# A change to a kernel

A Trainium2 kernel in Tile. Each change is traced through the code before it is run; then its result is given, and at the end why.

## The inputs

From the reference program:

~~~python
D_MODEL = 2048
BATCH = 1
SEQ = 256
DEPTH = 2
N_EVEN = (DEPTH + 1) // 2
N_ODD = DEPTH // 2
SSD_WIDTH = D_MODEL
SSD_HEAD_DIM = 64
SSD_HEADS = SSD_WIDTH // SSD_HEAD_DIM
SSD_GROUPS = 4
SSD_STATE = 128
SSD_CONV = 4
SSD_CHUNK = 256
SSD_CONV_DIM = SSD_WIDTH + 2 * SSD_GROUPS * SSD_STATE
ATT_HEADS = 16
ATT_HEAD_DIM = 128
ATT_WIDTH = ATT_HEADS * ATT_HEAD_DIM
MOBA_BLOCK = 256
MOBA_TOPK = 3
MOBA_Q_CHUNK = 64
ROPE_THETA = 500000.0
ROPE_DIM = ATT_HEAD_DIM // 4
_Z_END = SSD_WIDTH
_XBC_END = _Z_END + SSD_CONV_DIM
_DT_END = _XBC_END + SSD_HEADS
_Q_END = _DT_END + ATT_WIDTH
_K_END = _Q_END + ATT_WIDTH
_V_END = _K_END + ATT_WIDTH
IN0_WIDTH = _V_END + ATT_WIDTH
SPLITS0 = (_Z_END, _XBC_END, _DT_END, _Q_END, _K_END, _V_END)
MIX0_WIDTH = SSD_WIDTH + ATT_WIDTH
S5_WIDTH = D_MODEL
S5_GROUP = 16
S5_GROUPS = S5_WIDTH // S5_GROUP
S5_STATE = 64
S5_SCAN_CHUNK = 128
S5_C_STD = 0.5
DEEPNORM_ALPHA = (2 * DEPTH) ** 0.25
DEEPNORM_BETA = (8 * DEPTH) ** -0.25
~~~

The reference program's inputs, by name, type and shape:

~~~text
x: float32 [1, 256, 2048]
in0_w: float32 [1, 2048, 13344]
conv_w: float32 [1, 4, 3072]
conv_b: float32 [1, 3072]
dt_bias: float32 [1, 32]
a_log: float32 [1, 32]
ssd_d: float32 [1, 32]
ssd_norm_g: float32 [1, 2048]
out0_w: float32 [1, 4096, 2048]
in1_w: float32 [1, 2048, 4096]
s5_lam_re: float32 [1, 128, 64]
s5_lam_im: float32 [1, 128, 64]
s5_log_dt: float32 [1, 128]
s5_b_re: float32 [1, 128, 64, 16]
s5_b_im: float32 [1, 128, 64, 16]
s5_c_re: float32 [1, 128, 16, 64]
s5_c_im: float32 [1, 128, 16, 64]
s5_d: float32 [1, 2048]
glu_w: float32 [1, 2048, 4096]
out1_w: float32 [1, 2048, 2048]
ln_g: float32 [2, 2048]
ln_b: float32 [2, 2048]
~~~

## The kernel

This version passes the check below. Parts that the changes do not touch are left out, as marked.

~~~python
import math
from collections import deque
from contextlib import ExitStack
import numpy as np
import concourse.bass as bass
from concourse import mybir
F32 = mybir.dt.float32
F32R = mybir.dt.float32r
AF = mybir.ActivationFunctionType
OP = mybir.AluOpType
PSUM = bass.MemoryType.PSUM
DRAM = bass.MemoryType.DRAM
P = 128
S = 256
D = 2048
KT = D // P
UK = 2
# ... lines 18 to 24 stand in the diff
NEG = -1e30
SCALE = 128.0 ** -0.5
MAGIC = 12582912.0
PI_C1 = 6.28125
PI_C2 = float(np.float16(2 * math.pi - PI_C1))
PI_C3 = 2 * math.pi - PI_C1 - PI_C2
PI_LIM = 3.1415925
SLOT = np.array([[8 * (q // 4) + 4 * (q % 2) + 2 * ((q // 2 % 2) ^ h) + q // 2 % 2 for q in range(64)] for h in range(2)])
DUP = np.concatenate([SLOT[:, 4 * b : 4 * b + 4].reshape(-1) for b in range(16)])
GORDER = [16 * h + p + 8 * i for h in range(8) for p in range(8) for i in range(2)]
CONST = {}
PARAM = {}
def _fields(table, spec):
    at = 0
    for name, n in spec:
        table[name] = (at, at + n)
        at += n
    return at
NCONST = _fields(CONST, [("ident", 128), ("causal", 256), ("tril", 128), ("smask", 4),
                         ("kmask", 16), ("sgn", 2), ("rope", 256)])
NPARAM = _fields(PARAM, [("convw", 96), ("convb", 24), ("normg", 16), ("ln0g", 16), ("ln0b", 16),
                         ("ssdd", 32), ("dtb", 1), ("alog", 1), ("s5d", 64)])
def _constants():
    c = np.zeros((P, NCONST), np.float32)
    def put(name, a):
        lo, hi = CONST[name]
        c[: a.shape[0], lo:hi] = a.reshape(a.shape[0], -1)
    i = np.arange(P)
    put("ident", np.eye(P, dtype=np.float32))
    causal = np.zeros((P, 256), np.float32)
    causal[:, 128:] = np.where(i[None, :] <= i[:, None], 0.0, NEG)
    put("causal", causal)
    put("tril", (i[None, :] >= i[:, None]).astype(np.float32))
    put("smask", (i[:, None] % 4 == np.arange(4)[None, :]).astype(np.float32))
    put("kmask", ((i[:, None] // 4) % 16 == np.arange(16)[None, :]).astype(np.float32))
    sg = np.where(i < 64, -1.0, 1.0).astype(np.float32)
    put("sgn", np.stack([sg, -sg], 1))
    inv = np.float32(500000.0) ** (-(np.arange(16, dtype=np.float32) * np.float32(2.0) / np.float32(32)))
    ang = np.arange(S, dtype=np.float32)[:, None] * inv[None, :].astype(np.float32)
    cos, sin = np.cos(ang).astype(np.float32).T, np.sin(ang).astype(np.float32).T
    one, zero = np.ones_like(cos), np.zeros_like(cos)
    put("rope", np.concatenate([cos, one, cos, one, sin, zero, -sin, zero], 0))
    return c
def _chunk(w):
    k, n = w.shape
    return w.reshape(k // (UK * P), UK, P, n // 512, 512).transpose(3, 0, 2, 1, 4).reshape(-1, P, UK * 512)
def _chunk4(w):
    k, n = w.shape
    return w.reshape(k // (4 * P), 4, P, n // 256, 256).transpose(3, 0, 2, 1, 4).reshape(-1, P, UK * 512)
def _blocks(w0, w1):
    w0, w1 = (w.reshape(KT // 2, 2, P, 512) for w in (w0, w1))
    pairs = [[w0[:, 0], w1[:, 1]], [w0[:, 1], w1[:, 0]]]
    return np.stack([np.concatenate(p, 2) for p in pairs], 1).reshape(-1, P, UK * 512)
def _layout(inp):
    f = {k: np.asarray(v) for k, v in inp.items()}
    x = f["x"][0]
    a = {}
    a["consts"] = _constants()
    a["xt"] = np.ascontiguousarray(x.T.reshape(KT, P, S).transpose(1, 0, 2))
    a["xn"] = np.ascontiguousarray(x.reshape(2, P, 4, 512).transpose(2, 1, 0, 3))
    w = f["in0_w"][0]
    z, xs, b, c, dt = w[:, :2048], w[:, 2048:4096], w[:, 4096:4608], w[:, 4608:5120], w[:, 5120:5152]
    q, k, v, g = (w[:, 5152 + 2048 * i : 7200 + 2048 * i] for i in range(4))
    perm = np.concatenate([np.r_[0:16, 32:48, 16:32, 48:128] + 128 * h for h in range(16)])
    q, k = q[:, perm], k[:, perm]
    a["wdt"] = np.ascontiguousarray(dt.reshape(KT, P, 32).transpose(1, 0, 2))
    cols = [_chunk(b)] + [_chunk4(m) for m in (c, xs, z)]
    for h in range(4):
        cols += [(_chunk if i == 2 else _chunk4)(m[:, 512 * h : 512 * h + 512]) for i, m in enumerate((q, k, v, g))]
    a["wi0"] = np.concatenate(cols, 0)
    w = f["out0_w"][0].reshape(32, P, D)
    order = list(range(16, 28)) + list(range(16)) + list(range(28, 32))
    tail = list(range(16, 32)) + list(range(16))
    a["wo0"] = np.concatenate([_chunk(w[tail if c == 3 else order, :, 512 * c : 512 * c + 512].reshape(4096, 512)) for c in range(4)], 0)
    w = f["in1_w"][0]
    a["wi1"] = np.concatenate([_chunk(w[:, :512]), _chunk4(w[:, 512:2048]), _chunk(w[:, 2048:])], 0)
    gw = f["glu_w"][0]
    w = np.stack([gw[:, :1024].reshape(D, 4, 256), gw[:, 2048:3072].reshape(D, 4, 256)], 2)
    first = [0, 1, 2, 3, 4, 5, 8, 9, 10, 11, 12, 13, 6, 7, 14, 15]
    w = _chunk(w.reshape(D, 2048))
# ... lines 105 to 140 left out
def trunk(tc, io, out):
    nc = tc.nc
    V, A, G, T = nc.vector, nc.scalar, nc.gpsimd, nc.tensor
# ... lines 144 to 147 left out
    with ExitStack() as top:
        enter = top.enter_context
        cst = enter(tc.tile_pool(name="cst", bufs=1))
        slot = enter(tc.tile_pool(name="slot", bufs=1))
        st = enter(tc.tile_pool(name="st", bufs=4))
        main = enter(tc.tile_pool(name="main", bufs=1, space=PSUM))
# ... lines 154 to 178 left out
        line = {}
# ... lines 180 to 189 left out
        def split_high(n, raw, wh):
            with inline(A):
                ins = A.activation(wh, raw, AF.Copy)
# ... lines 193 to 195 left out
        def split(n, raw, wh, wl, high=None):
            high = high or split_high(n, raw, wh)
            with inline(V):
                low = V.tensor_tensor(wl, raw, wh.bitcast(F32), op=OP.subtract)
# ... lines 200 to 204 left out
        def split_to(i):
            while nsplit[0] <= min(i, len(units) - 1):
# ... lines 207 to 212 left out
                raw = st.tile([P, UK, 512], F32, tag="raw", name=nm("raw"))
                if n == 0:
                    wh = st.tile([P, UK, 512], F32R, tag="wh", name=nm("wh"))
                    wl = st.tile([P, UK, 512], F32R, tag="wl", name=nm("wl"))
                    for k in range(UK):
                        chained(nc.sync, nc.sync.dma_start, raw[:, k, :], units[n][:, k * 512 : k * 512 + 512])
                    for k in range(UK):
                        xpart(k)
                        chained(A, A.activation, wh[:, k, :], raw[:, k, :], AF.Copy)
                        chained(V, V.tensor_tensor, wl[:, k, :], raw[:, k, :], wh[:, k, :].bitcast(F32), op=OP.subtract)
# ... lines 223 to 229 left out
                lastraw[0] = f(nc.sync, nc.sync.dma_start, raw.rearrange("p k n -> p (k n)"), units[n])
                at = room.get(n, n)
                pool, th, tl = (keep[0], f"wh{at % 8}", f"wl{at % 8}") if at in keep[1] else (st, "wh", "wl")
                wh = pool.tile([P, UK, 512], F32R, tag=th, name=nm("wh"))
                wl = pool.tile([P, UK, 512], F32R, tag=tl, name=nm("wl"))
                split(n, raw, wh, wl)
        jobs = deque()
# ... lines 237 to 240 left out
        def run(job):
            with ExitStack() as pin:
                for ins in splits.get(min(unit[0] + 2, nsplit[0] - 1), ()):
                    pin.enter_context(tc.issue_after(ins.ins))
                job()
        def pump(left):
            n = -(-len(jobs) // max(left, 1))
            for _ in range(n):
                run(jobs.popleft())
            if back:
                goal[1] += len(back) / max(goal[0] - unit[0], 1)
            while back and goal[1] >= 1.0:
                run(back.popleft())
                goal[1] -= 1.0
        def drain():
            while jobs:
                run(jobs.popleft())
        def finish():
            while back:
                run(back.popleft())
# ... lines 261 to 263 left out
            return [main.tile([P, 512], F32, tag=f"m{turnno[0] % 2}{o}", name=nm("main")) for o in range(2)]
# ... lines 265 to 354 left out
        def product_apart(hl, nu, nk, after, mid=None, spare=None):
# ... lines 356 to 398 left out
        G.memset(wide.bitcast(F32), 0.0)
        G.memset(idle.bitcast(F32), 0.0)
# ... lines 401 to 415 left out
        with ExitStack() as l0:
            wk = l0.enter_context(tc.tile_pool(name="wk", bufs=1))
# ... lines 418 to 424 left out
            def xpiece(i):
                def go():
# ... lines 427 to 431 left out
                    f(V, V.tensor_tensor, xl[:, ks, :], xr, xh[:, ks, :].bitcast(F32), op=OP.subtract)
# ... lines 433 to 440 left out
            def xpart(k):
                xr = xr0[k]
                chained(A, A.activation, xh[:, k, :], xr, AF.Copy)
                chained(V, V.tensor_tensor, xl[:, k, :], xr, xh[:, k, :].bitcast(F32), op=OP.subtract)
# ... lines 445 to 450 left out
            def dt_mm():
# ... lines 452 to 455 left out
                V.tensor_tensor(wdp[:, :, 32:64], wdt, wdp[:, :, 0:32].bitcast(F32), op=OP.subtract)
# ... lines 457 to 464 left out
            def dt_jobs():
# ... lines 466 to 475 left out
                def soft2():
                    sx, na, e, r = h["d"]
                    u, w2, pl, dtv = h["e"]
                    G.tensor_tensor(u, e, r, op=OP.mult)
                    G.tensor_tensor(w2, u, u, op=OP.mult)
                    G.tensor_scalar(pl, w2, 1.0 / 17, None, op0=OP.mult)
                def series(k0, k1):
                    def go():
                        u, w2, pl, dtv = h["e"]
                        for k in range(k0, k1, -1):
                            G.tensor_scalar(pl, pl, 1.0 / (2 * k + 1), None, op0=OP.add)
                            G.tensor_tensor(pl, pl, w2 if k else u, op=OP.mult)
# ... lines 488 to 514 left out
            def conv_jobs(ps, ft, f0, acc):
# ... lines 516 to 525 left out
                jobs.extend([tap(f0 + o, p) for o, p in enumerate(ps)])
            def silu_job(dst, acc):
                jobs.append(lambda: A.activation(dst, acc, AF.Silu))
# ... lines 529 to 533 left out
            jobs.append(dt_mm)
# ... lines 535 to 538 left out
            for i in range(2):
                conv_jobs(product_pairs(xpair), 4, 2 * i, acc)
                if i == 0:
                    jobs.append(dts_todo.popleft())
# ... lines 543 to 558 left out
            ta = fmem[:, 2304:3072].rearrange("p (a n) -> p a n", a=3)
            tb = fmem[:, 3072:4096].rearrange("p (a n) -> p a n", a=4)
# ... lines 561 to 565 left out
            def trig_jobs():
                ex, th, kk = (ta[:, i, :] for i in range(3))
                sn, sh, co, t0 = (tb[:, i, :] for i in range(4))
# ... lines 569 to 574 left out
                def wrap():
# ... lines 576 to 578 left out
                    V.tensor_scalar(kk, kk, MAGIC, None, op0=OP.subtract)
# ... lines 580 to 595 left out
            def table_jobs():
                em, ex, th, lr = dtl[:, 0:192], ta[:, 0, 0:192], ta[:, 1, 0:192], ta[:, 2, 0:192]
                sn, sh, co, t0 = (tb[:, i, 0:192] for i in range(4))
# ... lines 599 to 601 left out
                def parts():
                    V.scalar_tensor_tensor(em, ex, 1.0, em, op0=OP.add, op1=OP.mult)
                    V.tensor_tensor(em, em, co, op=OP.mult)
                    V.tensor_tensor(em, em, sh, op=OP.subtract)
# ... lines 606 to 618 left out
                def weights():
                    V.tensor_tensor(th, th, em, op=OP.subtract)
# ... lines 621 to 626 left out
                def times(out, a, b, n):
# ... lines 628 to 630 left out
                    V.tensor_tensor(out[0], tp, tq, op=OP.subtract)
# ... lines 632 to 640 left out
                def q(i):
                    return [tb[:, 2 * (i // 2), 128 * (i % 2) + 64 * r : 128 * (i % 2) + 64 * r + 64] for r in range(2)]
                def qpower(i):
                    def go():
                        times(q(i), [m[:, 128:192] for m in (wr, wi)] if i == 3 else q(i + 1), [m[:, 128:192] for m in (lr, li)], 64)
                        if i % 2 == 0:
                            nc.gpsimd.dma_start(qd[i : i + 2].rearrange("s p x -> p s x"), tb[:, i, :].rearrange("p (s x) -> p s x", s=2))
# ... lines 648 to 655 left out
            def phasors(b):
                sl = slice(4 * b, 4 * b + 4)
                cs, p0, p1 = (c2([P, 2, 4, 64]) for _ in range(3))
                G.memset(cs[:, 0, :, 0:1], 1.0)
                G.memset(cs[:, 1, :, 0:1], 0.0)
                for i in range(2):
                    G.tensor_copy(cs[:, i, :, 1], phi[:, i, sl])
                n = 1
                while n < 64:
                    m = min(n, 63 - n)
                    for i, p in enumerate((p0, p1)):
                        G.tensor_tensor(p[:, :, :, 0:m], cs[:, :, :, 1 : m + 1],
                                        cs[:, i, :, n : n + 1].unsqueeze(1).to_broadcast([P, 2, 4, m]), op=OP.mult)
                    G.tensor_tensor(cs[:, 0, :, n + 1 : n + 1 + m], p0[:, 0, :, 0:m], p1[:, 1, :, 0:m], op=OP.subtract)
                    G.tensor_tensor(cs[:, 1, :, n + 1 : n + 1 + m], p0[:, 1, :, 0:m], p1[:, 0, :, 0:m], op=OP.add)
# ... lines 671 to 673 left out
            def block_jobs(b):
# ... lines 675 to 680 left out
                def loads():
# ... lines 682 to 686 left out
                    for i in range(2):
                        src = qd[:, 64 * i + 4 * b : 64 * i + 4 * b + 4, :].rearrange("s a x -> s (a x)")
                        nc.sync.dma_start(lt[64 * i : 64 * i + 64].rearrange("p a r n -> p (a r n)"),
                                          src.unsqueeze(0).to_broadcast([16, 4, 512]))
                def wides():
# ... lines 692 to 694 left out
                    wr, wi = (wri[:, i, gs].unsqueeze(2).to_broadcast([P, 8, 16]) for i in range(2))
                    V.tensor_tensor(tm[:, 0], bc[:, 0], wr, op=OP.mult)
                    V.tensor_tensor(tm[:, 1], bc[:, 1], wi, op=OP.mult)
                    t0, t1 = (tm[:, i].unsqueeze(3).to_broadcast([P, 8, 16, 4]) for i in range(2))
                    V.tensor_tensor(bb, t0, t1, op=OP.add)
                def fcs():
# ... lines 701 to 703 left out
                    lr, li = (lam[:, i, gs, :].unsqueeze(2).to_broadcast([P, 8, 16, 3]) for i in range(2))
                    ca, cb = (bc[:, i].unsqueeze(3).to_broadcast([P, 8, 16, 3]) for i in (2, 3))
# ... lines 706 to 709 left out
                def ets():
# ... lines 711 to 713 left out
                    for r, dst in enumerate((et, te)):
                        V.tensor_tensor(dst, lt, bt[:, r].unsqueeze(2).to_broadcast([P, 4, 2, 64]), op=OP.mult)
                    V.tensor_tensor(et[:, :, 0], et[:, :, 0], te[:, :, 1], op=OP.subtract)
# ... lines 717 to 732 left out
                def mts():
                    pk = hk["pk"].rearrange("p (a m t) -> p a m t", m=16, t=4)
                    dc = PR("s5d")[:, 4 * b - 4 : 4 * b + 4].unsqueeze(2).to_broadcast([P, 8, 16])
                    dd = pp.tile([P, 8, 16], F32, tag="tm", name=nm("dd"))
                    om = hk["om"] = pp.tile([P, 8, 16, 4], F32, tag="om", name=nm("om"))
                    V.tensor_tensor(dd, C("kmask").unsqueeze(1).to_broadcast([P, 8, 16]), dc, op=OP.mult)
# ... lines 739 to 759 left out
            def xs_jobs(j):
# ... lines 761 to 770 left out
                while held:
                    jobs.append(held.popleft())
# ... lines 773 to 778 left out
            G.memset(ssq, 0.0)
            G.memset(ones, 1.0)
            def head_jobs(k):
# ... lines 782 to 785 left out
                def load():
                    d["c"] = a4([P, 4, S])
                    src = cumd[4 * (k // 2) : 4 * (k // 2) + 4].rearrange("h n -> (h n)")
                    nc.sync.dma_start(d["c"].rearrange("p h n -> p (h n)"), src.unsqueeze(0).to_broadcast([P, 4 * S]))
# ... lines 790 to 796 left out
                def weigh():
                    df = d[b]
                    for i, h in heads:
# ... lines 800 to 804 left out
                        V.scalar_tensor_tensor(dg, ident.unsqueeze(1).to_broadcast([P, 2, P]), PR("ssdd")[:, h : h + 1], dg,
# ... lines 806 to 815 left out
                def comb():
# ... lines 817 to 820 left out
                    for f in range(2):
                        G.tensor_tensor(ssq, ssq, jk[:, f, :], op=OP.add)
# ... lines 823 to 849 left out
            for j in range(4):
                for i in range(2):
                    ps = product_pairs(xpair)
                    jobs.append(sumsilu(ps, sz[:, 4 * j + 2 * i : 4 * j + 2 * i + 2, :]))
                if j == 0:
                    jobs.extend(held)
# ... lines 856 to 858 left out
            cosb = C("rope")[0:64].unsqueeze(1).to_broadcast([64, 2, S])
            sinb = C("rope")[64:128].unsqueeze(1).to_broadcast([64, 2, S])
            def rope_jobs(dst):
                def rot(i, ps):
                    def go():
# ... lines 864 to 870 left out
                        turns.append(G.tensor_tensor(q[0:64], q[0:64], tm, op=OP.add))
                    return go
                for i in range(2):
                    jobs.append(rot(i, product_pairs(xpair)))
            def attn_jobs(g, qT, kT, v, sg):
                for hp in range(2):
# ... lines 877 to 911 left out
                    def pv(hp=hp, hold=hold):
# ... lines 913 to 928 left out
                        V.tensor_tensor(ybl[:, f : f + 2, :], sv, ybh[:, f : f + 2, :].bitcast(F32), op=OP.subtract)
                    jobs.extend([score(0), score(1), turn, pv])
            for g in range(4):
# ... lines 932 to 937 left out
                jobs.extend([lambda ps=ps, v=v, t=t: A.activation(v[:, t, :], ps[t], AF.Copy) for t in range(2)])
# ... lines 939 to 946 left out
                for i in range(2):
                    ps = product_pairs(xpair)
                    jobs.append(sumsilu(ps, sg[:, 2 * i : 2 * i + 2, :]))
# ... lines 950 to 952 left out
            def ya_job(i):
                def go():
                    fs = slice(4 * i, 4 * i + 4)
                    A.activation(yah[:, fs, :], sz[:, fs, :], AF.Copy)
                    V.tensor_tensor(yal[:, fs, :], sz[:, fs, :], yah[:, fs, :].bitcast(F32), op=OP.subtract)
                return go
            for i in range(4):
                jobs.insert(3 * i, ya_job(i))
# ... lines 961 to 978 left out
            jobs.append(lambda ps=ps: res0(a4([P, 2, 512]), ps, 0, (0, 1)))
            for j in range(1, 3):
                ps = product("x", mixhl, 2 * CU)
                if j < 2:
                    jobs.append(lambda ps=ps, j=j: res0(a4([P, 2, 512]), ps, j, (0, 1)))
            drain()
            finish()
        def lnrow(i):
            return io["lnr"][i : i + 1, :].to_broadcast([P, D])
# ... lines 988 to 992 left out
        with ExitStack() as lt:
            tp = lt.enter_context(tc.tile_pool(name="tp", bufs=1))
            keep[0], keep[1] = tp, range(unit[0] + 2 * CU - NKEEP, unit[0] + 2 * CU)
            jobs.append(lambda ps=ps: res0(tp.tile([P, 2, 512], F32, tag="xr", name="xr2"), ps, 2, (0, 1)))
# ... lines 997 to 1020 left out
            def parted(t, f0):
                pv = tail[t, f0].rearrange("p f (c s) -> p f s c", s=4)
                hv, lv = (x1t[n][:, f0 : f0 + 4, P * t : P * t + P].rearrange("p f (s c) -> p f s c", s=4) for n in "hl")
                chained(A, A.activation, hv, pv, AF.Copy)
                return lambda: chained(V, V.tensor_tensor, lv, pv, hv.bitcast(F32), op=OP.subtract)
# ... lines 1026 to 1034 left out
            def norm(t):
                chained(V, V.reciprocal, mr0[:, t, 2:3], mr0[:, t, 2:3])
                for i in range(2):
                    xv = x1n[:, t, 1024 * i : 1024 * i + 1024]
                    chained(V, V.tensor_scalar, xv, xv, mr0[:, t, 0:1], mr0[:, t, 2:3], op0=OP.subtract, op1=OP.mult)
# ... lines 1040 to 1105 left out
        with ExitStack() as l1:
            wk = l1.enter_context(tc.tile_pool(name="wk1", bufs=2))
# ... lines 1108 to 1158 left out
            def ssm(b):
# ... lines 1160 to 1162 left out
                def load():
# ... lines 1164 to 1166 left out
                    d["cos"] = ph[:, 0, :].unsqueeze(1).to_broadcast([P, 2, 256])
                    d["sin"] = ph[:, 1, :].unsqueeze(1).to_broadcast([P, 2, 256])
                def table():
                    rt = d["rt"] = w1("rt", [P, 4, 64])
                    G.memset(rt[:, :, 0:1], 0.0)
                    G.tensor_copy(rt[:, :, 1:], rho[:, 4 * b : 4 * b + 4].unsqueeze(2).to_broadcast([P, 4, 63]))
# ... lines 1173 to 1192 left out
                def rec1():
                    p1, p2 = turned(None)
                    V.tensor_tensor(p1[:, 0], p1[:, 0], p2[:, 1], op=OP.add)
                    V.tensor_tensor(p1[:, 1], p1[:, 1], p2[:, 0], op=OP.subtract)
                    d["p"] = p1
                def rec2():
# ... lines 1199 to 1203 left out
                    V.tensor_tensor(gt[:, 0], p1[:, 0], p2[:, 1], op=OP.subtract)
                    V.scalar_tensor_tensor(gt[:, 1], p1[:, 1], -1.0, p2[:, 0], op0=OP.mult, op1=OP.subtract)
# ... lines 1206 to 1240 left out
            def y_load(j):
                y5[j] = [w1("ut", [P, 2, S]) for i in range(2)]
                for i in range(2):
                    nc.gpsimd.dma_start(y5[j][i], halved(yd[j], i))
            def y_split(j):
                if j == 0:
                    yy = big("AB", [P, 2, KT, S], F32R)
                    y5["h"], y5["l"] = yy[:, 0], yy[:, 1]
                for i, t in ((i, t) for i in range(2) for t in range(2)):
                    fs = slice(4 * j + 2 * i, 4 * j + 2 * i + 2)
                    src = y5[j][i].rearrange("p f (s t c) -> p t f s c", s=4, t=2)[:, t]
                    hv, lv = (y5[n][:, fs, P * t : P * t + P].rearrange("p f (s c) -> p f s c", s=4) for n in "hl")
                    A.activation(hv, src, AF.Copy)
                    V.tensor_tensor(lv, src, hv.bitcast(F32), op=OP.subtract)
            for b in range(16):
                ssm(b)
                if b % 2 == 0:
                    at(2 * b - 2, lambda b=b: u_load(b // 2))
                if b % 4 == 3:
                    at(2 * b + 7, lambda b=b: y_load(b // 4))
                    at(2 * b + 10, lambda b=b: y_split(b // 4))
            sg1 = wk.tile([P, 2, D], F32, tag="sg1", bufs=1, name="sg1")
            for j in range(8):
                if j == 0:
                    jobs.append(u_first(first1))
                elif j < 4:
                    def half(ps, i, j=j):
                        ut = w1("ut", [P, 2, S])
                        u_sum(ps, ut)
                        u_store(ut, j, i)
                    for i in range(2):
                        ps = product_pairs(x1pair)
                        jobs.append(lambda ps=ps, i=i, f=half: f(ps, i))
                else:
                    ps = product("x", x1hl)
                    jobs.append(lambda ps=ps, j=j: [A.activation(sg1[:, t, 512 * j - 2048 : 512 * j - 1536], ps[t], AF.Silu) for t in range(2)])
                if j == 0:
                    back.extend([lambda fs=fs: [f() for f in fs] for t, fs in sorted(steps.items())])
                    goal[0] = unit[0] + 7*CU+10
            def y5hl(k):
                return (y5["h"], y5["l"]), k
            y2 = big("CF", [P, 2, KT, S], F32R)
            y2h, y2l = y2[:, 0], y2[:, 1]
            def turned_in(f0, rows):
                px = turnps[0](f0 // 2)
                transpose4(px, [rows[o][:, f * P : f * P + P] for f in range(2) for o in range(2)])
                pv = px.rearrange("p (f s c) -> p f s c", f=4, s=4)
                ho, lo = (y[:, f0 : f0 + 2, :].rearrange("p f (t c s) -> p (f t) s c", t=2, s=4) for y in (y2h, y2l))
                A.activation(ho, pv, AF.Copy)
                V.tensor_tensor(lo, pv, ho.bitcast(F32), op=OP.subtract)
            rest = lambda: None
            def glu_jobs(ps, j):
                d = {}
                def gate():
                    sb = w1("gt", [P, 2, 256])
                    t1 = d["t"] = w1("p1", [P, 2, 256])
                    for t in range(2):
                        A.activation(sb[:, t, :], ps[t][:, 256:512], AF.Sigmoid)
                    for t in range(2):
                        V.tensor_tensor(t1[:, t, :], ps[t][:, 0:256], sb[:, t, :], op=OP.mult)
                    V.tensor_tensor(t1, t1, sg1[:, :, 256 * j : 256 * j + 256], op=OP.mult)
                jobs.extend([gate, rest, rest, lambda: turned_in(2 * j, [d["t"][:, o, :] for o in range(2)])])
                sl = slice(512 * j, 512 * j + 512)
                def residual(r, op):
                    row = w1("p2", [P, 2, 256]).rearrange("p a n -> p (a n)")
                    nc.gpsimd.dma_start(row, lnrow(r)[:, sl])
                    xv = x1[:, :, sl]
                    return lambda: V.tensor_tensor(xv, xv, row.unsqueeze(1).to_broadcast([P, 2, 512]), op=op)
                f, g = residual(0, OP.mult), residual(1, OP.add)
                jobs.extend([f, g])
            def y2hl(k):
                return (y2h, y2l), k
            product_pair(y5hl, finish, glu_jobs)
            scan.close()
            forms = l1.enter_context(tc.tile_pool(name="fa", bufs=1)).tile([P, 2, NFAST, 2, 2, P], F32R, name="forms")
            def form_jobs():
                n = NFAST * 2 * S
                at = ExitStack()
                h = {}
                def whole():
# ... lines 1321 to 1334 stand in the diff
                                      for m in (h["x"], forms[:, 0], forms[:, 1]))
                        A.activation(hv, xv, AF.Copy)
                        V.tensor_tensor(lv, xv, hv.bitcast(F32), op=OP.subtract)
                        if i:
                            at.close()
                    return go
                return [whole, sums, rest, rest, parts(0), parts(1)]
            def fast_unit(raws, fast, second):
                def go(n):
                    raw = st.tile([P, UK, 512], F32, tag="raw", name=nm("raw"))
                    lastraw[0] = nc.sync.dma_start(raw.rearrange("p k n -> p (k n)"), units[n])
                    wh, wl = (st.tile([P, UK, 512], F32R, tag=t, name=nm(t)) for t in ("wh", "wl"))
                    if not (fast and second):
                        raws[0] = raw
                        split(n, raw, wh, wl)
# ... lines 1350 to 1358 stand in the diff
                    for t, pool, bufs in ((ta, fx, 2), (tb, st, 4)):
                        th, tl = (pool.tile([P, UK, 512], F32R, tag=tag, bufs=bufs, name=nm(tag)) for tag in ("wh", "wl"))
                        high = A.activation(th, t, AF.Copy)
                        low = V.tensor_tensor(tl, t, th.bitcast(F32), op=OP.subtract)
                        got.append((th, tl))
                    splits[n] = (high, low)
                    ready[n] = got
                    nsplit[0] += 1
                return go
            def glu_group(g):
                ps, kinds = {}, [True] * NFAST + [False] * (CU - NFAST)
                def mm(name, x, w, first, last):
                    tag = {"1": "m00", "5": "m01", "6": "m10", "7": "m11", "x": "m00", "2": "g0", "3": "g1", "4": "g2"}[name]
                    start = name not in ps
                    if start:
                        ps[name] = (main if tag[0] == "m" else gp).tile([P, 512], F32, tag=tag, name=nm("main" if tag[0] == "m" else "more"))
                    (xh, xl), (wh, wl) = x, w
                    for i, (l, r) in enumerate(((xh, wh), (xh, wl), (xl, wh))):
                        T.matmul(ps[name], l, r, start=start and i == 0, stop=last and i == 2, skip_group_check=True)
                def act(k, t):
                    return [y5[n][:, k, t * P : t * P + P] for n in "hl"]
                def sub(w, j):
                    return [m[:, j, :] for m in w]
                t = {}
                def tile(tag):
                    return w1(tag, [P, 2, 256]).rearrange("p a n -> p (a n)")
                def middle():
                    t["1"], t["3"] = tile("p1"), tile("gt")
                    A.activation(t["1"], ps["1"], AF.Copy)
                    t["2"] = tile("p1")
                    V.tensor_tensor(t["2"], ps["6"], t["1"], op=OP.add)
                    V.tensor_tensor(t["3"], t["2"], ps["5"], op=OP.subtract)
                def middle2():
                    t["4"] = tile("gt")
                    V.tensor_tensor(t["2"], t["2"], ps["7"], op=OP.add)
                    V.tensor_tensor(t["4"], t["2"], ps["5"], op=OP.subtract)
                def end():
                    V.tensor_tensor(t["4"], ps["x"], t["4"], op=OP.add)
                    A.activation(t["4"], t["4"], AF.Sigmoid)
                    V.tensor_tensor(t["3"], ps["3"], t["3"], op=OP.add)
                    A.activation(t["3"], t["3"], AF.Sigmoid)
                    V.tensor_tensor(t["1"], ps["2"], t["1"], op=OP.add)
                    V.tensor_tensor(t["2"], ps["4"], t["2"], op=OP.add)
# ... lines 1402 to 1408 stand in the diff
                    return lambda: turned_in(4 * g + 2 * i, [t["12"[o]][:, 256 * i : 256 * i + 256] for o in range(2)])
                for i, fast in enumerate(kinds):
                    split_to(unit[0] + 3)
                    first, last = i in (0, NFAST), i in (NFAST - 1, CU - 1)
                    a, b = ready.pop(unit[0]), ready.pop(unit[0] + 1)
                    x = {(k, o): act(2 * i + k, o) for k in range(2) for o in range(2)}
                    if fast:
                        s = {(k, o): [forms[:, n, i, k, o, :] for n in range(2)] for k in range(2) for o in range(2)}
                        b, ta, tb = b
                        for name, xv, w in (("1", x[0, 0], sub(a, 0)), ("3", s[1, 0], sub(a, 1)), ("2", x[1, 0], sub(b, 0)),
                                            ("5", s[1, 1], sub(ta, 0)), ("7", s[0, 1], sub(ta, 1)),
                                            ("6", s[0, 0], sub(tb, 0)), ("4", x[1, 1], sub(tb, 1))):
                            mm(name, xv, w, first, last and name in "1567")
                    else:
                        for name in "x324" if i == CU - 1 else "234x":
                            o, n = int(name in "4x"), int(name in "3x")
                            for k in range(2):
                                mm(name, x[k, o], sub(a, k) if k == n else sub(b, n), first, i == CU - 1 and k == 1)
                    unit[0] += 2
                    if i == NFAST - 1:
                        jobs.extendleft([middle2, middle])
                    pump(CU - 1 - i)
                end()
                jobs.extend([gate(0), gate(1), half(0), half(1)])
            for j in range(2, 4):
                if j == 2:
                    jobs.extend(form_jobs())
                ps = product("x", y5hl)
                glu_jobs(ps, j)
                if j == 2:
                    fx = l1.enter_context(tc.tile_pool(name="fx", bufs=1))
                    base = unit[0] + CU
                    for g in range(2):
                        for i in range(CU):
                            raws = [None]
                            for k in range(2):
                                special[base + 16 * g + 2 * i + k] = fast_unit(raws, i < NFAST, k)
            jobs.popleft()()
            scanps.close()
            gp = l1.enter_context(tc.tile_pool(name="gp", bufs=1, space=PSUM))
            turnps[0] = lambda j: gp.tile([P, 512], F32, tag="turn", name=nm("turn"))
            for g in (2, 3):
                glu_group(g)
            first2 = product("x", y2hl)
        with ExitStack() as l2:
            tp = l2.enter_context(tc.tile_pool(name="tp2", bufs=1))
            tpp = l2.enter_context(tc.tile_pool(name="tpp", bufs=1, space=PSUM))
            keep[0], keep[1] = tp, range(unit[0] + 2 * CU, unit[0] + 3 * CU)
            gb1 = big("AB", [P, 2, D])
            nc.gpsimd.dma_start(gb1[:, 0, :], lnrow(2))
            nc.gpsimd.dma_start(gb1[:, 1, :], lnrow(3))
            def res1(ps, j, t):
                dst = x1[:, t, 512 * j : 512 * j + 512]
                V.scalar_tensor_tensor(dst, dst, ALPHA, ps[t], op0=OP.mult, op1=OP.add)
                V.bn_stats(st1[:, t, j, :], dst)
            for j in range(3):
                ps = product("x", y2hl, prelude=lambda u: split_to(unit[0] + 3 + u) if j == 2 else None) if j else first2
                for t in range(2):
                    jobs.append(lambda ps=ps, j=j, t=t: res1(ps, j, t))
            def whole(t):
                mr = mr1[:, t]
                def first():
                    res1(ps_t[t], 3, t)
                    norm_stats(st1[:, :, 0:4, :], mr1, t)()
                    V.scalar_tensor_tensor(mr[:, 3:4], mr[:, 0:1], -1.0, mr[:, 2:3], op0=OP.mult, op1=OP.mult)
                def piece(i):
                    def go():
                        sl = slice(576 * i, min(576 * i + 576, D))
                        xv = x1[:, t, sl]
                        if i == 3:
                            A.activation(xv, xv, AF.Identity, bias=mr[:, 3:4], scale=mr[:, 2:3])
                            G.tensor_tensor(xv, xv, gb1[:, 0, sl], op=OP.mult)
                            G.tensor_tensor(xv, xv, gb1[:, 1, sl], op=OP.add)
                        else:
                            V.scalar_tensor_tensor(xv, xv, mr[:, 0:1], gb1[:, 0, sl], op0=OP.subtract, op1=OP.mult)
                            V.scalar_tensor_tensor(xv, xv, mr[:, 2:3], gb1[:, 1, sl], op0=OP.mult, op1=OP.add)
                        (nc.sync if i % 2 else nc.scalar).dma_start(out[t * P : t * P + P, sl], xv)
                    return go
                return [first] + [piece(i) for i in (3, 0, 1, 2)]
            NB = 360
            NV = (640, 304, 384)
            xg = tp.tile([P, 2, NB], F32, name="xg")
            gn = tp.tile([P, 2, NB], F32, name="gn")
            def scaled_row(i):
                def go():
                    sl = slice(NB * i, NB * i + NB)
                    A.activation(gn[:, i, :], gb1[:, 0, sl], AF.Copy, scale=-1.0)
                    V.tensor_tensor(xg[:, i, :], x1[:, 1, sl], gb1[:, 0, sl], op=OP.mult)
                return go
            def last():
                t = 1
                mr = mr1[:, t]
                chain = []
                def then(f, *args, **kw):
                    with ExitStack() as pin:
                        if chain:
                            pin.enter_context(tc.issue_after(chain[-1].ins))
                        chain.append(f(*args, **kw))
                pf = [tpp.tile([P, 512], F32, name=f"tail{i}")[:, 0:NB] for i in range(2)]
                for i in range(2):
                    T.matmul(pf[i], ident, xg[:, i, :], start=True, stop=False)
                low, high = x1[:, t, 1536 : 1536 + S], x1[:, t, 1536 + S :]
                then(V.scalar_tensor_tensor, x1[:, t, 1536:], x1[:, t, 1536:], ALPHA, ps_t[t][t], op0=OP.mult, op1=OP.add)
                then(V.bn_stats, st1[:, t, 3, :], low)
# ... lines 1513 to 1523 left out
                def centre(i):
                    xv = x1[:, t, sls[i]]
                    then(V.scalar_tensor_tensor, xv, xv, mr[:, 0:1], gb1[:, 0, sls[i]], op0=OP.subtract, op1=OP.mult)
                def rescale(i):
                    xv = x1[:, t, sls[i]]
                    then(V.scalar_tensor_tensor, xv, xv, mr[:, 2:3], gb1[:, 1, sls[i]], op0=OP.mult, op1=OP.add)
                    nc.sync.dma_start(out[t * P : t * P + P, sls[i]], xv)
# ... lines 1531 to 1545 left out
            def after1(ps, t):
                ps_t[t] = ps
                if t == 0:
                    jobs.extend(whole(0) + [scaled_row(0), scaled_row(1)])
                else:
                    jobs.append(last)
# ... lines 1552 to 1567 left out
~~~

## The check

Each version is built for the chip and then run in the instruction-level simulator with its race detector on. The run must end, and the outputs must be finite and agree with the reference within bounds. A version can fail by a data race, a semaphore race, a deadlock, NaN or inf, wrong values, a read of memory that it has not written, or a refusal by the build. The simulator fills memory that was never written with NaN and refuses most reads of bytes that still belong to an earlier tile. Tile gives a tile its slot at its first write; tiles of one tag take their slots in the order in which the code first writes them, while other ready work may be reordered; a deadlock over slots is found when the kernel is built.

## Change 1, to the kernel above

~~~diff
--- before.py
+++ after.py
@@ -18,7 +18,7 @@
 CU = KT // UK
 ALPHA = 4.0 ** 0.25
 NKEEP = 6
-NFAST = 5
+NFAST = 2
 WARM0 = 10
 FIRST = 3
 EPS = 1e-5
@@ -1321,14 +1321,14 @@
                     h["x"] = at.enter_context(tc.tile_pool(name="fs", bufs=1)).tile([P, NFAST, 2, 2, P], F32, name="fsum")
                     xv, hv, lv = (m.rearrange("p i f t n -> p (i f t n)") if m is h["x"] else
                                   m[:, 0 : 2 * NFAST, :].rearrange("p k n -> p (k n)") for m in (h["x"], y5["h"], y5["l"]))
-                    G.tensor_tensor(xv, hv.bitcast(F32), lv.bitcast(F32), op=OP.add)
+                    V.tensor_tensor(xv, hv.bitcast(F32), lv.bitcast(F32), op=OP.add)
                 def sums():
                     x = h["x"]
                     a11, a12, a21, a22 = x[:, :, 0, 0], x[:, :, 1, 0], x[:, :, 0, 1], x[:, :, 1, 1]
-                    G.tensor_tensor(a22, a21, a22, op=OP.add)
-                    G.tensor_tensor(a21, a11, a21, op=OP.subtract)
-                    G.tensor_tensor(a11, a22, a11, op=OP.subtract)
-                    G.tensor_tensor(a12, a12, a11, op=OP.subtract)
+                    V.tensor_tensor(a22, a21, a22, op=OP.add)
+                    V.tensor_tensor(a21, a11, a21, op=OP.subtract)
+                    V.tensor_tensor(a11, a22, a11, op=OP.subtract)
+                    V.tensor_tensor(a12, a12, a11, op=OP.subtract)
                 def parts(i):
                     def go():
                         xv, hv, lv = (m.rearrange("p i f t n -> p (i f t n)")[:, n // 2 * i : n // 2 * i + n // 2]
@@ -1350,9 +1350,9 @@
                         return
                     ra = raws[0]
                     ta, tb = (fx.tile([P, 2, 512], F32, tag="mix", bufs=2, name=nm("mix")) for _ in range(2))
-                    G.tensor_tensor(ta, ra, raw[:, 1:2, :].to_broadcast([P, 2, 512]), op=OP.subtract)
-                    G.tensor_tensor(tb[:, 0, :], ta[:, 1, :], ra[:, 0, :], op=OP.add)
-                    G.tensor_tensor(tb[:, 1, :], raw[:, 0, :], tb[:, 0, :], op=OP.subtract)
+                    V.tensor_tensor(ta, ra, raw[:, 1:2, :].to_broadcast([P, 2, 512]), op=OP.subtract)
+                    V.tensor_tensor(tb[:, 0, :], ta[:, 1, :], ra[:, 0, :], op=OP.add)
+                    V.tensor_tensor(tb[:, 1, :], raw[:, 0, :], tb[:, 0, :], op=OP.subtract)
                     got = [(wh, wl)]
                     A.activation(wh[:, 0, :], raw[:, 0, :], AF.Copy)
                     V.tensor_tensor(wl[:, 0, :], raw[:, 0, :], wh[:, 0, :].bitcast(F32), op=OP.subtract)
@@ -1402,7 +1402,7 @@
                 def gate(o):
                     def go():
                         y, s = t["12"[o]], t["34"[o]]
-                        G.tensor_tensor(s, s, sg1[:, o, 512 * g : 512 * g + 512], op=OP.mult)
+                        V.tensor_tensor(s, s, sg1[:, o, 512 * g : 512 * g + 512], op=OP.mult)
                         V.tensor_tensor(y, y, s, op=OP.mult)
                     return go
                 def half(i):
~~~

### Trace

**Step 1. The diff, hunk by hunk.**
- Hunk 1: `NFAST = 5` becomes 2. This touches the shapes of `forms` and `fsum`, the list `kinds`, the `first`/`last` flags, the flag given to `fast_unit`, and the trip on which `middle` and `middle2` enter `jobs`.
- Hunk 2: five `G.tensor_tensor` in `whole` and `sums` move to `V`; buffers are `fsum` and `y5`.
- Hunk 3: three ops on the "mix" tiles `ta`, `tb` move to `V`; inputs are the `raw` tiles.
- Hunk 4: the multiply of `s` by `sg1` in `gate` moves to `V`; tags "gt" and `sg1`.

**Step 2. Are the moved ops legal on VectorE?** All operands are SBUF tiles starting at partition 0. The Trainium skill's VectorE page singles out two SBUF inputs that start in different quadrants as a hang risk; here both start in quadrant 0. In-place outputs such as `a22` coincide exactly with an input. The buffers are tracked tiles, so dependencies follow the new engine. Hunks 2 to 4 add V time and nothing else visible.

**Step 3. Do shapes and indices follow 2?** `forms` becomes [P,2,2,2,2,P], and `n = NFAST * 2 * S` = 1024, which matches 2·2·2·128 = 1024. `m[:, 0 : 2 * NFAST, :]` is 4·256 = 1024. `n // 2` = 512 per part. Memory only shrinks.

**Step 4. Does a slow trip compute the right product from the same weights?** `_blocks` gives a = [w0 k0, w1 k1] and b = [w0 k1, w1 k0] for every pair. The slow branch takes `sub(a, k) if k == n else sub(b, n)`. For n=0, k=1 that is b[0] = w0 k1; for n=1, k=0 it is b[1] = w1 k0. Both are right. Names "1567" stop at i=1, "x" starts at i=2, and "234" run from 0 to 7. The arithmetic holds for any NFAST from 1 to 7.

**Step 5. When do the jobs of group 2 run?** If the queue holds only the five jobs left from `glu_jobs(ps, 3)` after its gate, it is rest, rest, turn, f, g. At i=0, `pump(7)` runs one. At i=1, `jobs.extendleft([middle2, middle])` puts `middle` in front, and `pump(6)` runs ceil(6/6) = 1, namely `middle`. The turn now comes at i=4, after `middle`.

`middle` takes two "p1" tiles while `d["t"]`, also "p1", still awaits its transposes. If "p1" has two slots, `t["2"]` waits for those transposes. The transposes read `d["t"]`, already written, and the constant `ident`, and write a fresh "turn" bank. They are TensorE work, and `issue_after` in `run` pins only the engines of a split's `high` and `low` (A and V). Other ready work may be reordered, so no cycle shows here.

**Step 6. The same question for group 3.** The last trip of group 2 calls `pump(0)`, which empties `jobs`. Then `end()` runs and `jobs.extend([gate(0), gate(1), half(0), half(1)])` leaves exactly four. In group 3:
- i=0: ceil(4/7) = 1 runs gate(0).
- i=1: the queue becomes middle, middle2, gate(1), half(0), half(1); ceil(5/6) = 1 runs `middle`.
- i=2: ceil(4/5) = 1 runs `middle2`.
- i=3: ceil(3/4) = 1 runs gate(1).
- i=4: half(0). i=5: half(1).

With 5, the order was gate(0), gate(1), half(0), half(1) on trips 0 to 3 and `middle` on trip 4. So `middle` has overtaken three readers of the earlier group's tiles.

**Step 7. What does the overtaking `middle` need?** Its first write is `A.activation(t["1"], ps["1"], AF.Copy)` into a "p1" tile. Group 2's `t["1"]` and `t["2"]` both hold "p1". Both are read by `turned_in(4 * g + 2 * i, [t["12"[o]]...` for i=0 and i=1, and gate(1) multiplies into `t["2"]`. The definition of `w1` is left out; its visible pool is `tile_pool(name="wk1", bufs=2)`. With two slots, group 3's `t["1"]` waits for half(0) and half(1) of group 2, since each reads both tiles.

**Step 8. What waits on that activation?** At i=2 the slow branch first writes "x", and the tag map gives "x" and "1" the same bank tag: `"1": "m00"`, `"x": "m00"`. `main` has `bufs=1`, so "x" waits until `ps["1"]` has been read, that is, for the activation of step 7.

**Step 9. Can the old readers still run ahead by reordering?** Let group 3's units start at B. Gate(1) runs at i=3, after `unit[0] += 2`, so unit[0] = B+8. The `split_to(unit[0] + 3)` at the start of that trip, with unit[0] = B+6, left nsplit at B+10. The pin is `splits.get(min(unit[0] + 2, nsplit[0] - 1))` = splits[B+9]. Gate(1)'s V instructions are therefore issued after the `low` of unit B+9.

That `low` writes a "wl" tile of `st`, which has 4 slots. Slow trips take one "wh" and one "wl" per unit: B+4, B+5 at i=2, B+6, B+7 at i=3, B+8, B+9 at i=4. The "x" product reads `sub(b, 1)` for k=0 and `sub(a, 1)` for k=1, with both `wh` and `wl`. While "x" cannot start, B+4 to B+7 all stay held. Those are four slots, so unit B+8 gets none and B+9 none either.

**Step 10. The ring.** Group 3's `t["1"]` activation waits for a "p1" slot. That slot waits for the half transposes, which need `t["2"]` after gate(1). Gate(1) on V must follow split B+9. That split needs a "wl" slot, freed only by "x" matmuls of i=2. Those need bank m00, freed only by the `t["1"]` activation. Each edge is a data, slot or issue edge, so no reordering breaks it. Half(0) carries a second such edge: its A and V instructions are pinned to split B+11, and half(1) needs the "turn" bank they release.

**Step 11. Does moving the `sg1` multiply to V matter to the ring?** No: gate(1)'s second line, `V.tensor_tensor(y, y, s, op=OP.mult)`, was on V already and carries the pin.

**Step 12. Weighing.** The values, shapes and engine moves hold. The one fault is the slot ring in group 3, met on every schedule if "p1" has the pool's two slots. The only doubt is the unseen body of `w1`: a larger count there would loosen it. The forecast is that the build reports a deadlock over slots.

Verdict before the run: it deadlocks (chance of passing: 9 in 100).

### Result

The version deadlocked.

~~~text
DeadlockException: Deadlock detected!
Tile AB_2073_12584 (needed by I-12585, InstDMACopy from kernel.py::1458) is waiting for a slot of tag 'AB' of pool 'slot' (bufs=1); all of that tag's slots are held by AB_1603_9930.
Tile p1_1999_12156 (needed by I-12158, InstActivation from kernel.py::1387) is waiting for a slot of tag 'p1' of pool 'wk1' (bufs=2); all of that tag's slots are held by p1_1926_11814, p1_1928_11817.
Tile main_2008_12192 (needed by I-12193, InstMatmult from kernel.py::1377) is waiting for a slot of tag 'm00' of pool 'main' (bufs=1); all of that tag's slots are held by main_1986_12093.
Tile turn_2029_12319 (needed by I-12320, InstMatmult from kernel.py::395) is waiting for a slot of tag 'turn' of pool 'gp' (bufs=1); all of that tag's slots are held by turn_2022_12276.
Tile wh_2011_12204 (needed by I-12206, InstActivation from kernel.py::192) is waiting for a slot of tag 'wh' of pool 'st' (bufs=4); all of that tag's slots are held by wh_1994_12125, wh_1997_12131, wh_2003_12164, wh_2006_12170.
Tile raw_2023_12283 (needed by I-12284, InstDMACopy from kernel.py::1345) is waiting for a slot of tag 'raw' of pool 'st' (bufs=4); all of that tag's slots are held by raw_2010_12202, raw_2013_12208, raw_2016_12240, raw_2019_12246.
If the tiles on a line above must be live at the same time, raise bufs= for their tag or give some of them another tag.
  line 1564, in kernel: with _tile.TileContext(nc, schedule_with_timeline_sim=True) as tc:
~~~

## Trying a fix

Steps 6 to 10 found this ring: `p1_1999` (line 1387) waits on `p1_1926` and `p1_1928`, `main_2008` on `main_1986`, `wh_2011` on four held slots; `turn_2029` is half(1)'s bank. The earlier group's jobs must precede `middle`, and `middle` must precede the first "x" trip.

~~~diff
--- before.py
+++ after.py
@@ -1427,5 +1427,6 @@
                     unit[0] += 2
                     if i == NFAST - 1:
-                        jobs.extendleft([middle2, middle])
+                        drain()
+                        jobs.extend([middle, middle2])
                     pump(CU - 1 - i)
                 end()
~~~

At i=1, `drain()` pins gate(1) and both halves to split B+5, whose slot needs only matmuls of fast trips. Both "p1" slots then come free, `middle` follows in that pump, and "x" gets m00. `middle2` at i=2 is pinned to B+7, the fourth held unit. NFAST stays 2. The risk is the burst of jobs in group 2, or a fault in left-out code that the deadlock hid; neither looks likely. Chance of passing: 84 in 100.

The patched version passed the check.

The run confirms the new order for the check; the patched version was not run on a chip. The patch cures the fault and keeps NFAST = 2 and the engine moves. It gives up spreading the older jobs over later trips, in group 2 too, where the trace found no ring. "The earlier group's jobs must precede `middle`" is too strong as a rule of program order: by the printed code, gate(1) and half(0) need only pins no later than B+7.

## Why change 1 failed

The rule that decides the case comes from code and message: an instruction pinned by `issue_after` inherits the wait of its split for a slot, so an instruction that the release of a bank waits for, even indirectly, may not be pinned behind a split whose slot is freed only by that bank's next user.

On a chip. The build stops while the instructions are being ordered, so no program exists and nothing reaches a chip.

The trace in hindsight. Steps 6 to 10 decided it, and they hold. Step 7 rested on the unprinted `w1`; the message settles it with `bufs=2` for "p1" and two holders. It also confirms one slot for m00 and four for "wh". It names "wh" where step 9 named "wl"; a slow unit takes one of each, so the ring is the same. Step 2 was wrong that hunks 2 to 4 add V time "and nothing else visible": `whole`, `sums` and `gate` run as jobs under `run`, so their moved operations also come under the pin on V. As step 11 says of gate(1), this does not make the ring. The trace named no second fault, and the run of the patched version showed none.

To carry over. When a constant moves the trip on which jobs are put at the front of a paced queue, recompute which older jobs they overtake and which split each overtaken job is then pinned behind. Where the overtaking job waits for pinned instructions of an overtaken one, check that this split can get its slots before the overtaking job has freed its bank.
